# A change to a kernel

A Trainium2 kernel in Tile for eight cores. Each change is traced through the code before it is run; then its result is given, and at the end why.

## The inputs

From the reference program:

~~~python
D_MODEL = 1024
BATCH = 1
SEQ = 512
DEPTH = 4
N_MIXERS = 3
HEAD_DIM = 64
N_HEADS = D_MODEL // HEAD_DIM
Q_BLOCK = 128
NSA_KV_GROUPS = 4
NSA_CMP_LEN = 32
NSA_CMP_STRIDE = 16
NSA_CMP_HIDDEN = 256
NSA_SEL_LEN = 64
NSA_TOP_N = 16
NSA_WINDOW = 512
NSA_IN_DIM = N_HEADS * HEAD_DIM + 6 * NSA_KV_GROUPS * HEAD_DIM + 3 * N_HEADS
SB_IN_DIM = 3 * N_HEADS * HEAD_DIM
SWA_KV_HEADS = 2
SWA_WINDOW = 128
SWA_IN_DIM = (N_HEADS + 2 * SWA_KV_HEADS) * HEAD_DIM
D_FF = 2816
CONV_WIDTH = 3
RMS_EPS = 1e-6
NEG_INF = -1e30
SEL_FORCE = 1e4
N_NSA_LAYERS = (DEPTH + 2) // 3
N_SB_LAYERS = (DEPTH + 1) // 3
N_SWA_LAYERS = DEPTH // 3
kernel_name = "hybrid_nsa_stickbreak_swasink_convffn"
_drawn_inputs = setup_float32
def setup_float32(seed: int = 0) -> dict:
    key = jax.random.key(0)
    ks = jax.random.split(key, 20)
    f32 = jnp.float32
    hd = N_HEADS * HEAD_DIM
    def nrm(k, shape, fan_in):
        return jax.random.normal(k, shape, f32) * fan_in ** -0.5
    return {
        'x': jax.random.normal(ks[0], (BATCH, SEQ, D_MODEL), f32),
        'norm_g': 1.0 + 0.1 * jax.random.normal(ks[1], (DEPTH, 4, D_MODEL), f32),
        'nsa_w_in': nrm(ks[2], (N_NSA_LAYERS, D_MODEL, NSA_IN_DIM), D_MODEL),
        'nsa_cmp_pos': 0.1 * jax.random.normal(ks[3], (N_NSA_LAYERS, 2, NSA_CMP_LEN, HEAD_DIM), f32),
        'nsa_cmp_w1': nrm(ks[4], (N_NSA_LAYERS, 2, NSA_CMP_LEN * HEAD_DIM, NSA_CMP_HIDDEN), NSA_CMP_LEN * HEAD_DIM),
        'nsa_cmp_w2': nrm(ks[5], (N_NSA_LAYERS, 2, NSA_CMP_HIDDEN, HEAD_DIM), NSA_CMP_HIDDEN),
        'nsa_w_out': nrm(ks[6], (N_NSA_LAYERS, hd, D_MODEL), hd),
        'sb_w_in': nrm(ks[7], (N_SB_LAYERS, D_MODEL, SB_IN_DIM), D_MODEL),
        'sb_w_out': nrm(ks[8], (N_SB_LAYERS, hd, D_MODEL), hd),
        'swa_w_in': nrm(ks[9], (N_SWA_LAYERS, D_MODEL, SWA_IN_DIM), D_MODEL),
        'swa_sinks': 0.5 * jax.random.normal(ks[10], (N_SWA_LAYERS, N_HEADS), f32),
        'swa_w_out': nrm(ks[11], (N_SWA_LAYERS, hd, D_MODEL), hd),
        'ffn_w_up': nrm(ks[12], (DEPTH, D_MODEL, 2 * D_FF), D_MODEL),
        'ffn_conv_w': nrm(ks[13], (DEPTH, CONV_WIDTH, 2 * D_FF), CONV_WIDTH),
        'ffn_conv_b': 0.02 * jax.random.normal(ks[14], (DEPTH, 2 * D_FF), f32),
        'ffn_w_down': nrm(ks[15], (DEPTH, D_FF, D_MODEL), D_FF),
    }
def setup_float32(seed=0):
    import zlib
    import numpy as np
    out = dict(_drawn_inputs(seed))
    spreads = {}
    factors = {}
    for name, (base, spread) in spreads.items():
        noise = np.random.default_rng([zlib.crc32(name.encode()), seed]).standard_normal(out[name].shape)
        drawn = base * np.exp(spread * noise) if base else spread * noise
        out[name] = jnp.asarray(drawn.astype(out[name].dtype))
    for name, factor in factors.items():
        out[name] = (out[name] * factor).astype(out[name].dtype)
    return out
def setup_inputs():
    return {k: jnp.asarray(v).astype(jnp.bfloat16) for k, v in setup_float32(0).items()}
~~~

## The kernel

This version passes the check below. Parts that the changes do not touch are left out, as marked.

~~~python
import ml_dtypes
import numpy as np
import concourse.bass as bass
from concourse import mybir
BF = mybir.dt.bfloat16
F32 = mybir.dt.float32
ACTF = mybir.ActivationFunctionType
OP = mybir.AluOpType
AX = mybir.AxisListType
RG = [list(range(8))]
NEG = -1.0e30
D, S, H, DH, FF = 1024, 512, 16, 64, 2816
FC = FF // 8
EPS = 1e-6
JP = [128, 128, 96]
def input_shard_spec():
    return {"x": (None, ("core_a", "core_b", "hbm"), None)}
def _host_tables():
    p = np.arange(128)
    x = np.arange(512)
    ident = np.eye(128, dtype=np.float32)
    pair = (p[:, None] % 64 == p[None, :] % 64).astype(np.float32)
    mdiag = np.where(p[None, :] >= p[:, None], 0.0, NEG)
    mstrict = np.where(p[None, :] > p[:, None], 0.0, NEG)
    mlow = np.where(p[None, :] < p[:, None], 0.0, NEG)
    ntri = np.where(p[:, None] >= p[None, :], -1.0, 0.0)
    n = np.arange(32)
    cmpm = np.where(x[None, :] >= 16 * n[:, None] + 31, 0.0, NEG)
    cmpm[31] = NEG
    cmpm = np.concatenate([cmpm, np.zeros((96, 512))], 0)
    swap = np.roll(ident, 64, 1)
    bfc = np.concatenate([ident, pair, mstrict, mdiag, mlow, ntri, cmpm, swap], 1).astype(np.float32)
    slopes = 2.0 ** (-8.0 * np.arange(1, 17) / 16)
    core = np.zeros((8, 128, 1568), np.float32)
    for c in range(8):
        for hh in range(2):
            s = slopes[2 * c + hh]
            b = np.where(x[None, :] - 384 <= p[:, None], s * (x[None, :] - 384.0), NEG)
            core[c, :, hh * 512:(hh + 1) * 512] = b
            y = np.arange(256)
            dist = 128 + p[:, None] - y[None, :]
            w = np.where((dist >= 0) & (dist < 128), s * (y[None, :] - 128.0), NEG)
            core[c, :, 1056 + hh * 256:1056 + (hh + 1) * 256] = w
            o = 1024 + hh * 16
            for j in range(4):
                core[c, :, o + j] = s * (128 * j + p)
                core[c, :, o + 4 + j] = -s * 128 * j
            core[c, :32, o + 8] = s * (16 * n + 31)
    t = np.arange(512).reshape(4, 128).T
    cb = np.zeros((8, 128, 2, 4, 32), np.float32)
    for c in range(8):
        for hh in range(2):
            s = slopes[2 * c + hh]
            cb[c, :, hh] = np.where(t[:, :, None] >= (16 * n + 31)[None, None, :], s * (16 * n + 31.0)[None, None, :], NEG)
    cb[..., 31] = NEG
    return bfc, core, cb.reshape(8, 128, 256)
def kernel(tc, ins, outs):
    nc = tc.nc
    out = outs[0]
    V, A, P, T, SP = nc.vector, nc.scalar, nc.gpsimd, nc.tensor, nc.sync
    from contextlib import ExitStack
    es = ExitStack()
    with es:
        const = es.enter_context(tc.sbuf_pool(name="const", bufs=1))
        wp = es.enter_context(tc.sbuf_pool(name="wp", bufs=1))
        st = es.enter_context(tc.sbuf_pool(name="st", bufs=1))
        land = es.enter_context(tc.sbuf_pool(name="land", bufs=1))
        psum = es.enter_context(tc.psum_pool(name="psum", bufs=8))
        def ps(shape=None, dt=F32):
            return psum.tile(shape or [128, 512], dt, name="ps", tag="ps")
        def tabset(n):
            A.preload_act_table_set(n)
        A.preload_act_table_set("natural_log_exp_and_others")
        es.enter_context(tc.manual_schedule(engines={mybir.EngineType.SP, mybir.EngineType.PE, mybir.EngineType.Pool, mybir.EngineType.DVE,
                                                   mybir.EngineType.Activation}))
        pid = SP.partition_id()
        bfc_h, core_h, cb_h = _host_tables()
        t_bfc = nc.inline_tensor(bfc_h.astype(ml_dtypes.bfloat16), name="t_bfc")
        t_core = nc.inline_tensor(core_h, name="t_core")
        t_cb = nc.inline_tensor(cb_h, name="t_cb")
        xb = const.tile([128, 512], BF, name="xb")
        for hf in range(2):
            SP.dma_start(out=xb[hf * 64:(hf + 1) * 64, :], in_=ins["x"][0, :, hf * 512:(hf + 1) * 512])
        bfc = const.tile([128, 1408], BF, name="bfc")
        SP.dma_start(out=bfc[:, 0:256], in_=t_bfc[:, 0:256])
        def load_g(l, rows=(0, 4), g=None, eng=SP):
            if g is None:
                g = wp.tile([128, 4, 512], BF, name="g", tag="g", bufs=2)
            for hf in range(2):
                src = ins["norm_g"][l, rows[0]:rows[1], hf * 512:(hf + 1) * 512]
                eng.dma_start(out=g[hf * 64:(hf + 1) * 64, rows[0]:rows[1], :],
                             in_=src.unsqueeze(0).broadcast_to([64, rows[1] - rows[0], 512]))
            return g
        gts = {0: load_g(0, (0, 1), eng=A)}
        ident = bfc[:, 0:128]
        mstrict = bfc[:, 256:384]
        mdiag = bfc[:, 384:512]
        mband = bfc[:, 384:640]
        ntri = bfc[:, 640:768]
        cmpm = bfc[:, 768:1280]
        swap = bfc[:, 1280:1408]
        pair = const.tile([128, 128], F32, name="pair")
        nones = const.tile([128, 512], BF, name="nones")
        V.memset(nones[:], -1.0)
        def warm(n, into=None):
            if n:
                d = ps()[:] if into is None else into
                for _ in range(n):
                    T.matmul(d, lhsT=nones[:, 0:128], rhs=nones[:, 0:d.shape[-1]], start=True, stop=True)
        def wslice(w, c0, n, nm, j=None):
            a = w[j, :, c0] if j is not None else w[:, c0]
            return a.rearrange("(k p) c -> p k c", p=128)
        def load_nsa_in(j):
            w = wp.tile([128, 8, 518], BF, name="w_in", tag="w_in", bufs=1)
            W = ins["nsa_w_in"]
            kv = [1024 + t * 256 + (pid // 2) * 64 for t in range(6)]
            def ld(dst0, src0, n):
                SP.dma_start(out=w[:, :, dst0:dst0 + n],
                             in_=W[j, :, bass.ds(src0, n)].rearrange("(k p) c -> p k c", p=128))
# ... lines 120 to 122 left out
            def inc():
                ld(256, kv[0], 64)
                ld(320, kv[1], 64)
            def late():
                ld(384, kv[3], 64)
                ld(448, kv[5], 64)
                ld(512, 2560 + pid * 6, 6)
# ... lines 130 to 132 left out
            else:
                inc()
            return w
        def load_nsa_cmp(l, what):
            j = 0 if l == 0 else 1
            if what == "pos":
                w1 = wp.tile([128, 32, 256], BF, name="w1", tag="w1", bufs=1)
                w2 = wp.tile([128, 2, 2, 64], BF, name="w2", tag="w2", bufs=1)
                pos = wp.tile([32, 128], BF, name="pos", tag="pos", bufs=1)
                WT["cmp", l] = (w1, w2, pos)
                for c in range(2):
                    SP.dma_start(out=pos[:, c * 64:(c + 1) * 64], in_=ins["nsa_cmp_pos"][j, c])
                for c in range(2):
                    SP.dma_start(out=w2[:, c, :, :], in_=ins["nsa_cmp_w2"][j, c].rearrange("(m p) d -> p m d", p=128))
            else:
                SP.dma_start(out=WT["cmp", l][0][what * 64:(what + 1) * 64, :, :],
                             in_=ins["nsa_cmp_w1"][j, what].rearrange("(l d) h -> d l h", d=64))
        def load_sb_in():
            w = wp.tile([128, 8, 384], BF, name="w_in", tag="w_in", bufs=1)
            for t in range(3):
                SP.dma_start(out=w[:, :, t * 128:(t + 1) * 128],
                             in_=ins["sb_w_in"][0, :, bass.ds(t * 1024 + pid * 128, 128)].rearrange("(k p) c -> p k c", p=128))
            return w
        def load_swa_in():
            w = wp.tile([128, 8, 256], BF, name="w_in", tag="w_in", bufs=1)
            W = ins["swa_w_in"]
            kg = (pid // 4) * 64
            for d0, s0, n in [(0, pid * 128, 128), (128, 1024 + kg, 64), (192, 1152 + kg, 64)]:
                SP.dma_start(out=w[:, :, d0:d0 + n], in_=W[0, :, bass.ds(s0, n)].rearrange("(k p) c -> p k c", p=128))
            return w
        def load_wo(W, j):
            w = wp.tile([128, 8, 1024], BF, name="wo", tag="wo", bufs=1)
            SP.dma_start(out=w[:], in_=W[j].rearrange("(k p) c -> p k c", p=128))
            return w
        def load_up(l):
            w = wp.tile([128, 8, 2, FC], BF, name="wup", tag="wup", bufs=1)
            for gv in range(2):
                SP.dma_start(out=w[:, :, gv, :],
                             in_=ins["ffn_w_up"][l, :, bass.ds(gv * FF + pid * FC, FC)].rearrange("(k p) c -> p k c", p=128))
            return w
        def load_down(l, j, part):
            W = ins["ffn_w_down"][l].rearrange("(r q) c -> q r c", q=FC)
            if part in (None, 0):
                WT[j, l] = wp.tile([128, 8, 1024], BF, name=f"wd{j}", tag=f"wd{j}", bufs=1)
            rs = slice(0, 8) if part is None else slice(part * 4, part * 4 + 4)
            n = JP[j]
            SP.dma_start(out=WT[j, l][0:n, rs, :], in_=W[j * 128:j * 128 + n, rs])
        WT = {}
        gates_n = [0]
        def gate(src, chain):
            gates_n[0] += 1
            t = const.tile([1, 8], src.dtype, name=f"gate{gates_n[0]}")
            SP.dma_start(out=t[0:1, 0:2], in_=src)
            if chain:
                SP.dma_start(out=t[0:1, 4:6], in_=t[0:1, 0:2])
# ... lines 188 to 243 left out
        def run_plan(seg, l, src):
            if plan[seg, l]:
                gate(src, False)
                for what, ll in plan[seg, l]:
                    fetch(what, ll)
        fetch("in", 0)
        core = const.tile([128, 1568], F32, name="core")
        cbt = const.tile([128, 2, 4, 32], F32, name="cbt")
        bm = [core[:, hh * 512:(hh + 1) * 512] for hh in range(2)]
        bsw = [core[:, 1056 + hh * 256:1056 + (hh + 1) * 256] for hh in range(2)]
        col = [core[:, 1024 + hh * 16:1024 + (hh + 1) * 16] for hh in range(2)]
        cp = const.tile([16, 2, FC], BF, name="cp")
        snk = const.tile([128, 2], BF, name="snk")
        sink = const.tile([128, 2], F32, name="sink")
        cpt = const.tile([128, 2, 3, 16], F32, name="cpt")
        def load_core(c0, c1):
            SP.dma_start(out=core[:, c0:c1], in_=t_core[bass.ds(pid, 1), :, c0:c1].rearrange("o p f -> (o p) f"))
        def load_cp():
            for gv in range(2):
                SP.dma_start(out=cp[0:12, gv, :], in_=ins["ffn_conv_w"][:, :, bass.ds(gv * FF + pid * FC, FC)].rearrange("l k c -> (l k) c"))
                SP.dma_start(out=cp[12:16, gv, :], in_=ins["ffn_conv_b"][:, bass.ds(gv * FF + pid * FC, FC)])
            SP.dma_start(out=snk[:], in_=ins["swa_sinks"][0:1, bass.ds(pid * 2, 2)].broadcast_to([128, 2]))
        def conv_params():
            V.tensor_copy(sink[:], snk[:])
            for gv in range(2):
                for j in range(3):
                    n = JP[j]
                    pt = ps([128, 16], BF)
                    T.transpose(pt[0:n, :], cp[:, gv, j * 128:j * 128 + n], ident[0:16, 0:16])
                    V.tensor_copy(cpt[0:n, gv, j, :], pt[0:n, :])
        ag = [[land.tile([128, 8, 2, 64], BF, name=f"ag{k}_{a}") for a in range(4)] for k in range(2)]
        aa = [land.tile([128, 8, 64], BF, name=f"aa{k}") for k in range(2)]
        fa = [[land.tile([128, 8, 64], BF, name=f"fa{k}_{j}") for j in range(3)] for k in range(2)]
# ... lines 277 to 279 left out
        def exchange(dst, src, **kw):
            s = cc.sems[semi[0]]
            semi[0] += 1
            inc = cc.remote_dma_broadcast_einops(dst, src, remote_sem=s, **kw)
            cc.wait_inc(s, inc, acquire=[dst])
        h = st.tile([128, 512], F32, name="h", tag="h", bufs=2)
        P.tensor_copy(h[:], xb[:])
        def small(shape, nm, dt=F32):
            return st.tile(shape, dt, name=nm, tag=nm, bufs=2)
        eps_t = const.tile([128, 1], F32, name="eps_t")
        V.memset(eps_t[:], EPS)
        V.tensor_copy(pair[:], bfc[:, 128:256])
        nag = [0]
        KK = (0, 4, 1, 5, 2, 6, 3, 7)
        def big(nm):
            return st.tile([128, 512], F32, name=nm, tag="y", bufs=5)
        def rstd_row(v):
            pr = ps([128, 64])
            for a in range(2):
                T.matmul(pr[:], lhsT=v[:, a:a + 1].to_broadcast([128, 128]), rhs=pair[:, 0:64], start=(a == 0), stop=(a == 1))
            ln = small([128, 64], "ln64")
            A.activation(ln[:], pr[:], ACTF.Ln, bias=eps_t[:], scale=1.0 / D)
            rs = small([128, 64], "rs64")
            A.activation(rs[:], ln[:], ACTF.Exp, scale=-0.5)
            return rs
        def gather(halves, rs, first=False):
            pts = []
            for a in range(2):
                pt = ps([128, 2, 128], BF)
                for c in range(2):
                    T.transpose(pt[:, c, :], halves[a][:, c * 128:(c + 1) * 128], ident)
                pts.append(pt)
            buf = ag[nag[0] % 2]
            nag[0] += 1
            for a in range(4):
                hs = st.tile([128, 2, 64], BF, name="hs", tag="hs", bufs=8)
                V.tensor_tensor(hs[:], pts[a // 2][:, a % 2].rearrange("p (h t) -> p h t", h=2),
                                rs[:].unsqueeze(1).broadcast_to([128, 2, 64]), OP.mult)
                exchange(buf[a][:], hs[:], repeat="R p k f -> S p R k f")
            if first:
                run_plan("S", 0, hs[0:1, 0, 0:2])
            warm(7)
            return [buf[i // 2][:, :, i % 2, :] for i in range(8)]
        def first_gather(xb, g_ap):
            warm(8)
            ss = small([128, 2], "shh")
            for a in range(2):
                sq_half(xb[:, a * 256:(a + 1) * 256], ss[:, a:a + 1])
            hg = st.tile([128, 512], BF, name="hg", tag="hg", bufs=2)
            V.tensor_tensor(hg[:], xb[:], g_ap, OP.mult)
            rs = rstd_row(ss)
            return ss, gather([hg[:, 0:256], hg[:, 256:512]], rs, first=True)
        NX = {}
        def prep(h, g_pre):
            hG = st.tile([128, 512], F32, name="hG", tag="hG", bufs=1)
            P.tensor_tensor(hG[:], h[:], g_pre, OP.mult)
            NX["hG"] = hG
        def rstd_col(ss):
            pr = ps([128, 1])
            for a in range(2):
                T.matmul(pr[:], lhsT=pair[:], rhs=ss[:, a:a + 1], start=(a == 0), stop=(a == 1))
            ln = small([128, 1], "ln1")
            A.activation(ln[:], pr[:], ACTF.Ln, bias=eps_t[:], scale=1.0 / D)
            rs = small([128, 1], "rs1")
            A.activation(rs[:], ln[:], ACTF.Exp, scale=-0.5)
            return rs
        HALF = [slice(0, 256), slice(256, 512)]
        def sq_half(src, dst):
            junk = st.tile([128, 512], BF, name="sqj", tag="sqj", bufs=1)
            A.activation(junk[:, 0:256], src, ACTF.Square, accum_out=dst)
        def seam(u, h, shh, g_post, g_pre, after, seg):
            hG = NX["hG"]
            warm(2)
            ss, ss2, hu = small([128, 2], "ss2"), small([128, 2], "ssg"), small([128, 2], "hu")
            ug, uG = big("ug"), big("uG")
            junk = st.tile([128, 512], BF, name="mxj", tag="mxj", bufs=2)
            for a, sl in enumerate(HALF):
                sq_half(u[a][:], ss[:, a:a + 1])
                V.tensor_tensor(ug[:, sl], u[a][:], g_post[:, sl], OP.mult)
                P.tensor_tensor(uG[:, sl], ug[:, sl], g_pre[:, sl], OP.mult)
                V.tensor_tensor_reduce(junk[:, 0:256], ug[:, sl], h[:, sl], 2.0, 0.0, OP.mult, OP.add, hu[:, a:a + 1])
                V.tensor_tensor_reduce(junk[:, 256:512], ug[:, sl], ug[:, sl], 1.0, 0.0, OP.mult, OP.add, ss2[:, a:a + 1])
            rs = rstd_col(ss)
            warm(4)
            v1 = small([128, 2], "v1")
            V.scalar_tensor_tensor(v1[:], ss2[:], rs[:], hu[:], OP.mult, OP.add)
            v2 = small([128, 2], "v2")
            V.scalar_tensor_tensor(v2[:], v1[:], rs[:], shh[:], OP.mult, OP.add)
            rs2 = rstd_row(v2)
            t = st.tile([128, 512], BF, name="hg", tag="hg", bufs=2)
            for sl in HALF:
                V.scalar_tensor_tensor(t[:, sl], uG[:, sl], rs[:], hG[:, sl], OP.mult, OP.add)
            hb = gather([t[:, 0:256], t[:, 256:512]], rs2)
            hn = st.tile([128, 512], F32, name="h", tag="h", bufs=2)
            V.scalar_tensor_tensor(hn[:], ug[:], rs[:], h[:], OP.mult, OP.add)
            shn = small([128, 2], "shh")
            for a, sl in enumerate(HALF):
                sq_half(hn[:, sl], shn[:, a:a + 1])
            run_plan(*seg, shn[0:1, 0:2])
            after()
            return hn, shn, hb
        def out_mm(u, lhsT, w, rows, r, a, start, stop):
            for hf in range(2):
                c0 = hf * 512 + a * 256
                T.matmul(u[a][hf * 64:(hf + 1) * 64, :], lhsT=lhsT, rhs=w[0:rows, r, c0:c0 + 256], start=start, stop=stop)
        def proj_pairs(hb, specs):
            os_ = [ps() for _ in specs]
            for part in range(2):
                for o, (fn, n) in zip(os_, specs):
                    for kk in range(part * 4, part * 4 + 4):
                        for r0, lhsT in fn(KK[kk]):
                            T.matmul(o[r0:r0 + lhsT.shape[-1], :], lhsT=lhsT, rhs=hb[kk], start=(kk == 0), stop=(kk == 7))
            return os_
        def cols(w, c0, n):
            return (lambda k: [(0, w[:, k, c0:c0 + n])], n)
        def cols2(w, c0, c1):
            return (lambda k: [(0, w[:, k, c0:c0 + 64]), (64, w[:, k, c1:c1 + 64])], 128)
        def proj_tm(hb, w, c0, n, i, o):
            for kk in range(8):
                for r in range(2):
                    T.matmul(o[r * 64:(r + 1) * 64, :], lhsT=hb[kk][:, 2 * i + r, :], rhs=w[:, KK[kk], c0:c0 + n],
                             start=(kk == 0), stop=(kk == 7))
        WOUT = [16, 16, 16, 16]
        def act_tile(nm, shape, dt=BF, bufs=1):
            return st.tile(shape, dt, name=nm, tag=nm, bufs=bufs)
        def max_cols(Sps, bias, m):
            junk = st.tile([128, 512], BF, name="mxj", tag="mxj", bufs=2)
            n = Sps.shape[-1]
            V.tensor_tensor_reduce(junk[:, 0:n], Sps, bias, 1.0, -1.0e29, OP.add, OP.max, m)
        def out_proj(oT, cnt):
            dst = aa[cnt % 2]
            exchange(dst[:], oT[:], rearrange="R p (S f) -> S p R f", sizes={"f": 64})
            if cnt == 0:
                conv_params()
            run_plan("X", cnt, oT[0:1, 510:512])
            wo = WT["wo", cnt]
            u = [ps([128, 256]) for _ in range(2)]
            warm(WOUT[cnt], u[0][:])
            for a in range(2):
                for r in range(8):
                    out_mm(u, dst[:, r, :], wo, 128, r, a, r == 0, r == 7)
            return u
        def nsa(hb, w, cnt):
            qT = act_tile("qT", [128, 512])
            qsT = act_tile("qsT", [128, 512])
            kT = act_tile("kT", [128, 512])
            cT = act_tile("cT", [128, 512])
            pk, pq = proj_pairs(hb, [cols(w, 128, 128), cols(w, 0, 128)])
            V.tensor_copy(kT[:], pk[:])
            for sl in (slice(256, 512), slice(0, 256)):
                A.mul(qT[:, sl], pq[:, sl], 0.125)
            pc = ps()
            def proj_c(kks):
                for kk in kks:
                    T.matmul(pc[:], lhsT=w[:, KK[kk], 256:384], rhs=hb[kk], start=(kk == 0), stop=(kk == 7))
            def swap_q():
                pqs = ps()
                T.matmul(pqs[:], lhsT=swap, rhs=qT[:], start=True, stop=True)
                A.copy(qsT[:], pqs[:])
            vv = act_tile("vv", [128, 4, 2, 65])
            V.memset(vv[:, :, :, 64:65], 1.0)
            ge = act_tile("ge", [128, 4, 6], F32)
            def vproj(i2):
                pv = ps([128, 2, 256])
                for i in range(2):
                    proj_tm(hb, w, 384, 134, 2 * i2 + i, pv[:, i, 0:134])
                for i in range(2):
                    A.copy(vv[:, 2 * i2 + i, :, 0:64], pv[:, i, 0:128].rearrange("p (b d) -> p b d", b=2))
                A.activation(ge[:, 2 * i2:2 * i2 + 2, :], pv[:, :, 128:134], ACTF.Exp, scale=-1.0)
            hd = {(0, 1): 0, (0, 2): 1, (1, 1): 1, (1, 2): 0}
            qu = [qT, qsT]
            rows = {1: slice(0, 64), 2: slice(64, 128)}
            NM, PT = {}, {}
            SG = ((3,), (0, 2), (1,))
            PG = ((0,), (1, 3), (2,))
            Mx = [small([128, 2, 4], "m8") for _ in range(2)]
            for un in range(2):
                for b in (1, 2):
                    PT[un, b] = [None] * 4
            def s_grp(un, grp):
                sp_ = {b: ps() for b in (1, 2)}
                off = 0
                for i in grp:
                    n = (i + 1) * 128
                    for b in (1, 2):
                        T.matmul(sp_[b][:, off:off + n], lhsT=qu[un][rows[b], i * 128:(i + 1) * 128], rhs=kT[rows[b], 0:n],
                                 start=True, stop=True)
                    off += n
                off = 0
                for i in grp:
                    n = (i + 1) * 128
                    for b in (1, 2):
                        max_cols(sp_[b][:, off:off + n], bm[hd[un, b]][:, 512 - n:512], Mx[un][:, b - 1, i:i + 1])
                    off += n
            def negmax(un):
                nm = small([128, 2, 4], "nm8", BF)
                for b in (1, 2):
                    V.scalar_tensor_tensor(nm[:, b - 1, :], Mx[un][:, b - 1, :], -1.0, col[hd[un, b]][:, 4:8], OP.mult, OP.add)
                NM[un] = nm
            def p_grp_k(un, grp):
                tp = {b: ps() for b in (1, 2)}
                off = 0
                for j in grp:
                    n = 512 - 128 * j
                    for b in (1, 2):
                        T.matmul(tp[b][:, off:off + n], lhsT=kT[rows[b], j * 128:(j + 1) * 128], rhs=qu[un][rows[b], j * 128:512],
                                 start=(off == 0), stop=False, skip_group_check=True)
                    off += n
                return tp
            def p_grp_m(un, grp, tp):
                nm = NM[un]
                off = 0
                for j in grp:
                    n = 512 - 128 * j
                    for b in (1, 2):
                        T.matmul(tp[b][:, off:off + 128], lhsT=ident, rhs=mdiag, start=False, stop=False, skip_group_check=True)
                    for b in (1, 2):
                        for i in range(j, 4):
                            T.matmul(tp[b][:, off + (i - j) * 128:off + (i - j + 1) * 128],
                                     lhsT=nm[:, b - 1, i:i + 1].to_broadcast([128, 128]), rhs=ident, start=False, stop=True,
                                     skip_group_check=True)
                    off += n
                off = 0
                for j in grp:
                    n = 512 - 128 * j
                    for b in (1, 2):
                        pt = st.tile([128, n], BF, name=f"pt{j}", tag=f"pt{j}", bufs=4)
                        A.activation(pt[:], tp[b][:, off:off + n], ACTF.Exp, bias=col[hd[un, b]][:, j:j + 1])
                        PT[un, b][j] = pt
                    off += n
            hid = act_tile("hid", [128, 2, 2, 32])
            def compress_a():
                pos = WT["cmp", cnt][2]
                posT = act_tile("posT", [128, 32], BF)
                pp = ps([128, 32], BF)
                T.transpose(pp[:], pos[:], ident[0:32, 0:32])
                A.copy(posT[:], pp[:])
                flat = act_tile("flat", [128, 32, 31])
                for lo in range(2):
                    win = cT[:, lo * 16:lo * 16 + 496].rearrange("p (n l) -> p l n", l=16)
                    P.tensor_tensor(flat[:, lo * 16:(lo + 1) * 16, :], win,
                                    posT[:, lo * 16:(lo + 1) * 16].unsqueeze(2).broadcast_to([128, 16, 31]), OP.add)
                return flat
            def compress_b(flat):
                w1 = WT["cmp", cnt][0]
                hid_ps = [ps([128, 2, 32]) for _ in range(2)]
                for m in range(2):
                    for l in range(32):
                        for c in range(2):
                            T.matmul(hid_ps[c][:, m, 0:31], lhsT=w1[c * 64:(c + 1) * 64, l, m * 128:(m + 1) * 128],
                                     rhs=flat[c * 64:(c + 1) * 64, l, :], start=(l == 0), stop=(l == 31))
                he = act_tile("he", [128, 2, 2, 32], F32)
                for c in range(2):
                    A.activation(he[:, c, :, 0:31], hid_ps[c][:, :, 0:31], ACTF.Exp, scale=-1.0)
                A.activation(he[:, :, :, 0:31], he[:, :, :, 0:31], ACTF.Ln, bias=1.0)
                A.activation(he[:, :, :, 0:31], he[:, :, :, 0:31], ACTF.Exp, scale=-1.0)
                for c in range(2):
                    V.tensor_tensor(hid[:, c, :, 0:31], hid_ps[c][:, :, 0:31], he[:, c, :, 0:31], OP.mult)
            ckT = act_tile("ckT", [64, 32])
            cv = act_tile("cv", [32, 65])
            V.memset(cv[:, 64:65], 1.0)
            def compress_c():
                w2 = WT["cmp", cnt][1]
                pck = ps([64, 32])
                pcv = ps([32, 64])
                for m in range(2):
                    T.matmul(pck[:, 0:31], lhsT=w2[:, 0, m, :], rhs=hid[:, 0, m, 0:31], start=(m == 0), stop=(m == 1))
                for m in range(2):
                    T.matmul(pcv[0:31, :], lhsT=hid[:, 1, m, 0:31], rhs=w2[:, 1, m, :], start=(m == 0), stop=(m == 1))
                V.tensor_copy(ckT[:, 0:31], pck[:, 0:31])
                V.tensor_copy(cv[0:31, 0:64], pcv[0:31, :])
            def cmp_s():
                m = small([128, 2, 4], "mc")
                sp_ = ps([128, 2, 4, 32])
                for hh in range(2):
                    for i in range(4):
                        T.matmul(sp_[:, hh, i, 0:31], lhsT=qu[hh][0:64, i * 128:(i + 1) * 128], rhs=ckT[:, 0:31], start=True, stop=True)
                sc = small([128, 2, 4, 32], "sc")
                V.tensor_tensor(sc[:, :, :, 0:31], sp_[:, :, :, 0:31], cbt[:, :, :, 0:31], OP.add)
                V.tensor_reduce(m[:], sc[:, :, :, 0:31], axis=AX.X, op=OP.max)
                nm = small([128, 2, 4], "nmc", BF)
                V.tensor_scalar(nm[:], m[:], -1.0e29, -1.0, OP.max, OP.mult)
                NM["c"] = nm
            def cmp_p():
                nm = NM["c"]
                tps = [ps(), ps()]
                for hh in range(2):
                    T.matmul(tps[hh][0:31, :], lhsT=ckT[:, 0:31], rhs=qu[hh][0:64], start=True, stop=False, skip_group_check=True)
                for hh in range(2):
                    tp = tps[hh]
                    T.matmul(tp[0:31, :], lhsT=ident[:, 0:31], rhs=cmpm, start=False, stop=False, skip_group_check=True)
                    for i in range(4):
                        T.matmul(tp[0:31, i * 128:(i + 1) * 128], lhsT=nm[:, hh, i:i + 1].to_broadcast([128, 31]), rhs=ident,
                                 start=False, stop=True, skip_group_check=True)
                for hh in range(2):
                    pt = st.tile([32, 512], BF, name="ptc", tag="ptc", bufs=2)
                    A.activation(pt[0:31, :], tps[hh][0:31, :], ACTF.Exp, bias=col[hh][0:31, 8:9])
                    PT["c", hh] = pt
            proj_c(range(4))
            s_grp(0, SG[0])
            proj_c(range(4, 8))
            A.copy(cT[:], pc[:])
            s_grp(0, SG[1])
            s_grp(0, SG[2])
            swap_q()
            vproj(0)
            negmax(0)
            flat = compress_a()
            s_grp(1, SG[0])
            s_grp(1, SG[1])
            p_grp_m(0, PG[0], p_grp_k(0, PG[0]))
            s_grp(1, SG[2])
            negmax(1)
            p_grp_m(0, PG[1], p_grp_k(0, PG[1]))
            p_grp_m(0, PG[2], p_grp_k(0, PG[2]))
            compress_b(flat)
            p_grp_m(1, PG[0], p_grp_k(1, PG[0]))
            p_grp_m(1, PG[1], p_grp_k(1, PG[1]))
            vproj(1)
            P.tensor_scalar(ge[:], ge[:], 1.0, None, OP.add)
            compress_c()
            cmp_s()
            p_grp_m(1, PG[2], p_grp_k(1, PG[2]))
            prep(NX["h"], gts[cnt][:, 2, :])
            oT = act_tile("oT", [128, 512])
            order = {(0, 1): 0, (0, 2): 1, (1, 2): 0, (1, 1): 1}
            gsel = [slice(1, 6, 4), slice(2, 5, 2), slice(0, 4, 3)]
            ons = {}
            def pv(p, i2):
                O = ps([128, 2, 2, 65])
                for i in (2 * i2, 2 * i2 + 1):
                    if p < 2:
                        for b in (1, 2):
                            for j in range(i + 1):
                                T.matmul(O[:, i % 2, order[p, b], :], lhsT=PT[p, b][j][:, (i - j) * 128:(i - j + 1) * 128],
                                         rhs=vv[:, j, b - 1, :], start=(j == 0), stop=(j == i))
                    else:
                        for hh in range(2):
                            T.matmul(O[:, i % 2, hh, :], lhsT=PT["c", hh][0:31, i * 128:(i + 1) * 128], rhs=cv[0:31, :],
                                     start=True, stop=True)
                cf = small([128, 2, 2], "cf")
                V.scalar_tensor_tensor(cf[:], O[:, :, :, 64], 1e-30, ge[:, 2 * i2:2 * i2 + 2, gsel[p]], OP.max, OP.mult)
                V.reciprocal(cf[:], cf[:])
                on = st.tile([128, 2, 2, 64], BF, name="on", tag="on", bufs=6)
                V.tensor_tensor(on[:], O[:, :, :, 0:64], cf[:].unsqueeze(3).broadcast_to([128, 2, 2, 64]), OP.mult)
                ons[p, i2] = on
            po = [None, None]
            def fin(i2):
                po[i2] = ps([128, 2, 128])
                for i in range(2):
                    for p in (0, 1, 2):
                        T.matmul(po[i2][:, i, :], lhsT=ons[p, i2][:, i].rearrange("p h d -> p (h d)"), rhs=ident,
                                 start=(p == 0), stop=(p == 2))
                A.copy(oT[:, i2 * 256:(i2 + 1) * 256], po[i2][:].rearrange("p i t -> p (i t)"))
            pv(0, 0)
            pv(0, 1)
            cmp_p()
            pv(1, 0)
            pv(1, 1)
            pv(2, 0)
            fin(0)
            pv(2, 1)
            fin(1)
            return out_proj(oT, cnt)
        def sb(hb, w, cnt):
            qT = act_tile("qT", [128, 512])
            kT = act_tile("kT", [128, 512])
            pq, pk = proj_pairs(hb, [cols(w, 0, 128), cols(w, 128, 128)])
            A.mul(qT[:], pq[:], 0.125)
            V.tensor_copy(kT[:], pk[:])
            prep(NX["h"], gts[cnt][:, 2, :])
            v = act_tile("v", [128, 4, 128])
            pv = ps([128, 4, 128])
            for i in range(2):
                proj_tm(hb, w, 256, 128, i, pv[:, i, :])
            hr = [slice(0, 64), slice(64, 128)]
            zs = []
            bigs = [[ps() for _ in range(2)] for _ in range(3)]
# ... lines 658 to 660 left out
            for js in ((1, 3), (2,), (0,)):
                for j in js:
                    for hh in range(2):
                        T.matmul(zs[hh][j], lhsT=kT[hr[hh], j * 128:(j + 1) * 128], rhs=qT[hr[hh], j * 128:512],
                                 start=(j < 3), stop=True, skip_group_check=True)
            for j in (3, 2, 1, 0):
                for hh in range(2):
                    T.matmul(zs[hh][j][:, 0:128], lhsT=ident, rhs=mstrict, start=False, stop=True, skip_group_check=True)
            for i in range(2, 4):
                proj_tm(hb, w, 256, 128, i, pv[:, i, :])
            V.tensor_copy(v[:], pv[:])
            sps = {}
            for j in (3, 2, 1, 0):
                for hh in range(2):
                    s_ = st.tile([128, 512 - 128 * j], BF, name=f"pt{j}", tag=f"pt{j}", bufs=4)
                    A.activation(s_[:], zs[hh][j], ACTF.Softplus)
                    sps[hh, j] = s_
            tabset("natural_log_exp_and_others")
            for j in (3, 2, 1, 0):
                for hh in range(2):
                    zt = zs[hh][j]
                    for jj in range(3, j, -1):
                        T.matmul(zt[:, (jj - j) * 128:], lhsT=nones[:, 0:128], rhs=sps[hh, jj][:], start=False, stop=True, skip_group_check=True)
                for hh in range(2):
                    T.matmul(zs[hh][j], lhsT=ntri, rhs=sps[hh, j][:], start=False, stop=True, skip_group_check=True)
            aT = {}
            for j in range(4):
                for hh in range(2):
                    a_ = st.tile([128, 512 - 128 * j], BF, name=f"pt{j}", tag=f"pt{j}", bufs=4)
                    A.activation(a_[:], zs[hh][j], ACTF.Exp)
                    aT[hh, j] = a_
            po = [ps([128, 256]) for _ in range(2)]
            wt = ps()[:, 0:256]
            SBW = {(0, 0): 3, (0, 1): 4, (1, 2): 2, (1, 3): 1}
# ... lines 695 to 709 left out
        def swa(hb, w, cnt):
# ... lines 711 to 743 left out
            JB = ((0, 3), (1, 2))
# ... lines 745 to 760 left out
            PT = {}
            for grp in ((0,), (1, 2), (3,)):
# ... lines 763 to 768 left out
                for j in grp:
                    b, k = place[j]
                    for hh in range(2):
                        pt = st.tile([128, 512 - 128 * (j % 2)], BF, name=f"pt{j % 2}", tag=f"pt{j % 2}", bufs=4)
# ... lines 773 to 778 left out
            O = [ps([128, 2, 2, 65]) for _ in range(2)]
            ons = []
            for ip in range(2):
# ... lines 782 to 790 left out
                on = st.tile([128, 2, 2, 64], BF, name="on", tag="on", bufs=6)
# ... lines 792 to 798 left out
        def ffn(hb, l, wup):
            dsts = fa[l % 2]
            for j in range(3):
# ... lines 802 to 817 left out
                gT = st.tile([128, 512], BF, name="gT", tag="gT", bufs=2)
# ... lines 819 to 833 left out
        shh, hb = first_gather(xb, gts[0][:, 0, :])
# ... lines 835 to 856 left out
        for a in range(4):
            sl = slice(a * 128, (a + 1) * 128)
            ho = st.tile([128, 128], BF, name="ho", tag="hs", bufs=8)
# ... lines 860 to 867 left out
~~~

## The check

Each version is built for the chip and then run in the instruction-level simulator with its race detector on. The run must end, and the outputs must be finite and agree with the reference within bounds. A version can fail by a data race, a semaphore race, a deadlock, NaN or inf, wrong values, a read of memory that it has not written, or a refusal by the build. The simulator fills memory that was never written with NaN and refuses most reads of bytes that still belong to an earlier tile. Tile gives a tile its slot at its first write; tiles of one tag take their slots in the order in which the code first writes them, while other ready work may be reordered; a deadlock over slots is found when the kernel is built.

## Change 1, to the kernel above

~~~diff
--- before.py
+++ after.py
@@ -25,11 +25,8 @@
     mlow = np.where(p[None, :] < p[:, None], 0.0, NEG)
     ntri = np.where(p[:, None] >= p[None, :], -1.0, 0.0)
     n = np.arange(32)
-    cmpm = np.where(x[None, :] >= 16 * n[:, None] + 31, 0.0, NEG)
-    cmpm[31] = NEG
-    cmpm = np.concatenate([cmpm, np.zeros((96, 512))], 0)
     swap = np.roll(ident, 64, 1)
-    bfc = np.concatenate([ident, pair, mstrict, mdiag, mlow, ntri, cmpm, swap], 1).astype(np.float32)
+    bfc = np.concatenate([ident, pair, mstrict, mdiag, mlow, ntri, swap], 1).astype(np.float32)
     slopes = 2.0 ** (-8.0 * np.arange(1, 17) / 16)
     core = np.zeros((8, 128, 1568), np.float32)
     for c in range(8):
@@ -45,7 +42,6 @@
             for j in range(4):
                 core[c, :, o + j] = s * (128 * j + p)
                 core[c, :, o + 4 + j] = -s * 128 * j
-            core[c, :32, o + 8] = s * (16 * n + 31)
     t = np.arange(512).reshape(4, 128).T
     cb = np.zeros((8, 128, 2, 4, 32), np.float32)
     for c in range(8):
@@ -81,7 +77,7 @@
         xb = const.tile([128, 512], BF, name="xb")
         for hf in range(2):
             SP.dma_start(out=xb[hf * 64:(hf + 1) * 64, :], in_=ins["x"][0, :, hf * 512:(hf + 1) * 512])
-        bfc = const.tile([128, 1408], BF, name="bfc")
+        bfc = const.tile([128, 896], BF, name="bfc")
         SP.dma_start(out=bfc[:, 0:256], in_=t_bfc[:, 0:256])
         def load_g(l, rows=(0, 4), g=None, eng=SP):
             if g is None:
@@ -97,8 +93,7 @@
         mdiag = bfc[:, 384:512]
         mband = bfc[:, 384:640]
         ntri = bfc[:, 640:768]
-        cmpm = bfc[:, 768:1280]
-        swap = bfc[:, 1280:1408]
+        swap = bfc[:, 768:896]
         pair = const.tile([128, 128], F32, name="pair")
         nones = const.tile([128, 512], BF, name="nones")
         V.memset(nones[:], -1.0)
@@ -399,7 +394,7 @@
                 for r in range(2):
                     T.matmul(o[r * 64:(r + 1) * 64, :], lhsT=hb[kk][:, 2 * i + r, :], rhs=w[:, KK[kk], c0:c0 + n],
                              start=(kk == 0), stop=(kk == 7))
-        WOUT = [16, 16, 16, 16]
+        WOUT = [8, 16, 16, 8]
         def act_tile(nm, shape, dt=BF, bufs=1):
             return st.tile(shape, dt, name=nm, tag=nm, bufs=bufs)
         def max_cols(Sps, bias, m):
@@ -536,48 +531,44 @@
                 for c in range(2):
                     V.tensor_tensor(hid[:, c, :, 0:31], hid_ps[c][:, :, 0:31], he[:, c, :, 0:31], OP.mult)
             ckT = act_tile("ckT", [64, 32])
-            cv = act_tile("cv", [32, 65])
+            cv = act_tile("cv", [128, 65])
             V.memset(cv[:, 64:65], 1.0)
+            V.memset(hid[:, :, :, 31:32], 0.0)
             def compress_c():
                 w2 = WT["cmp", cnt][1]
                 pck = ps([64, 32])
-                pcv = ps([32, 64])
+                pcv = ps([128, 64])
                 for m in range(2):
-                    T.matmul(pck[:, 0:31], lhsT=w2[:, 0, m, :], rhs=hid[:, 0, m, 0:31], start=(m == 0), stop=(m == 1))
+                    T.matmul(pck[:], lhsT=w2[:, 0, m, :], rhs=hid[:, 0, m, :], start=(m == 0), stop=(m == 1))
                 for m in range(2):
-                    T.matmul(pcv[0:31, :], lhsT=hid[:, 1, m, 0:31], rhs=w2[:, 1, m, :], start=(m == 0), stop=(m == 1))
-                V.tensor_copy(ckT[:, 0:31], pck[:, 0:31])
-                V.tensor_copy(cv[0:31, 0:64], pcv[0:31, :])
+                    for i in range(4):
+                        T.matmul(pcv[32 * i:32 * i + 32, :], lhsT=hid[:, 1, m, :], rhs=w2[:, 1, m, :], start=(m == 0), stop=(m == 1))
+                V.tensor_copy(ckT[:], pck[:])
+                V.tensor_copy(cv[:, 0:64], pcv[:])
             def cmp_s():
                 m = small([128, 2, 4], "mc")
                 sp_ = ps([128, 2, 4, 32])
                 for hh in range(2):
                     for i in range(4):
-                        T.matmul(sp_[:, hh, i, 0:31], lhsT=qu[hh][0:64, i * 128:(i + 1) * 128], rhs=ckT[:, 0:31], start=True, stop=True)
+                        T.matmul(sp_[:, hh, i, :], lhsT=qu[hh][0:64, i * 128:(i + 1) * 128], rhs=ckT[:], start=True, stop=True)
                 sc = small([128, 2, 4, 32], "sc")
-                V.tensor_tensor(sc[:, :, :, 0:31], sp_[:, :, :, 0:31], cbt[:, :, :, 0:31], OP.add)
-                V.tensor_reduce(m[:], sc[:, :, :, 0:31], axis=AX.X, op=OP.max)
-                nm = small([128, 2, 4], "nmc", BF)
-                V.tensor_scalar(nm[:], m[:], -1.0e29, -1.0, OP.max, OP.mult)
-                NM["c"] = nm
-            def cmp_p():
-                nm = NM["c"]
-                tps = [ps(), ps()]
+                V.tensor_tensor(sc[:], sp_[:], cbt[:], OP.add)
+                V.tensor_reduce(m[:], sc[:], axis=AX.X, op=OP.max)
+                V.tensor_scalar(m[:], m[:], -1.0e29, None, OP.max)
+                V.tensor_tensor(sc[:], sc[:], m[:].unsqueeze(3).broadcast_to([128, 2, 4, 32]), OP.subtract)
+                pe = act_tile("pe", [128, 2, 128])
+                A.activation(pe[:], sc[:].rearrange("p h i n -> p h (i n)"), ACTF.Exp)
+                return pe
+            def cmp_t(pe):
+                pt = ps([128, 2, 128], BF)
                 for hh in range(2):
-                    T.matmul(tps[hh][0:31, :], lhsT=ckT[:, 0:31], rhs=qu[hh][0:64], start=True, stop=False, skip_group_check=True)
-                for hh in range(2):
-                    tp = tps[hh]
-                    T.matmul(tp[0:31, :], lhsT=ident[:, 0:31], rhs=cmpm, start=False, stop=False, skip_group_check=True)
-                    for i in range(4):
-                        T.matmul(tp[0:31, i * 128:(i + 1) * 128], lhsT=nm[:, hh, i:i + 1].to_broadcast([128, 31]), rhs=ident,
-                                 start=False, stop=True, skip_group_check=True)
-                for hh in range(2):
-                    pt = st.tile([32, 512], BF, name="ptc", tag="ptc", bufs=2)
-                    A.activation(pt[0:31, :], tps[hh][0:31, :], ACTF.Exp, bias=col[hh][0:31, 8:9])
-                    PT["c", hh] = pt
-            proj_c(range(4))
+                    T.transpose(pt[:, hh, :], pe[:, hh, :], ident)
+                peT = act_tile("peT", [128, 2, 128])
+                V.tensor_copy(peT[:], pt[:])
+                PT["c"] = peT
+            proj_c(range(3))
             s_grp(0, SG[0])
-            proj_c(range(4, 8))
+            proj_c(range(3, 8))
             A.copy(cT[:], pc[:])
             s_grp(0, SG[1])
             s_grp(0, SG[2])
@@ -594,13 +585,11 @@
             p_grp_m(0, PG[2], p_grp_k(0, PG[2]))
             compress_b(flat)
             p_grp_m(1, PG[0], p_grp_k(1, PG[0]))
-            p_grp_m(1, PG[1], p_grp_k(1, PG[1]))
             vproj(1)
             P.tensor_scalar(ge[:], ge[:], 1.0, None, OP.add)
+            p_grp_m(1, PG[1], p_grp_k(1, PG[1]))
             compress_c()
-            cmp_s()
-            p_grp_m(1, PG[2], p_grp_k(1, PG[2]))
-            prep(NX["h"], gts[cnt][:, 2, :])
+            pe = cmp_s()
             oT = act_tile("oT", [128, 512])
             order = {(0, 1): 0, (0, 2): 1, (1, 2): 0, (1, 1): 1}
             gsel = [slice(1, 6, 4), slice(2, 5, 2), slice(0, 4, 3)]
@@ -615,8 +604,8 @@
                                          rhs=vv[:, j, b - 1, :], start=(j == 0), stop=(j == i))
                     else:
                         for hh in range(2):
-                            T.matmul(O[:, i % 2, hh, :], lhsT=PT["c", hh][0:31, i * 128:(i + 1) * 128], rhs=cv[0:31, :],
-                                     start=True, stop=True)
+                            rw = slice(32 * i, 32 * i + 32)
+                            T.matmul(O[:, i % 2, hh, :], lhsT=PT["c"][rw, hh, :], rhs=cv[rw, :], start=True, stop=True, tile_position=(32 * i, 0))
                 cf = small([128, 2, 2], "cf")
                 V.scalar_tensor_tensor(cf[:], O[:, :, :, 64], 1e-30, ge[:, 2 * i2:2 * i2 + 2, gsel[p]], OP.max, OP.mult)
                 V.reciprocal(cf[:], cf[:])
@@ -632,13 +621,15 @@
                                  start=(p == 0), stop=(p == 2))
                 A.copy(oT[:, i2 * 256:(i2 + 1) * 256], po[i2][:].rearrange("p i t -> p (i t)"))
             pv(0, 0)
+            p_grp_m(1, PG[2], p_grp_k(1, PG[2]))
+            prep(NX["h"], gts[cnt][:, 2, :])
             pv(0, 1)
-            cmp_p()
+            cmp_t(pe)
+            pv(2, 0)
+            pv(2, 1)
             pv(1, 0)
             pv(1, 1)
-            pv(2, 0)
             fin(0)
-            pv(2, 1)
             fin(1)
             return out_proj(oT, cnt)
         def sb(hb, w, cnt):
~~~

### Trace

1. The diff, hunk by hunk.
 - Host tables: `cmpm` leaves `bfc`, and column `o + 8` of `core` stays zero.
 - `bfc` goes from 1408 to 896 columns. `swap` moves to 768:896.
 - `WOUT` becomes `[8, 16, 16, 8]`, which is the count of warm matmuls into `u[0]`.
 - `cv` grows to 128 partitions. A memset zeroes column 31 of `hid`.
 - `compress_c` writes `pck` over 32 columns, and `pcv` as four copies on 128 partitions.
 - `cmp_s` works on 32 columns, subtracts the max and writes `pe` by Exp. `cmp_p`, with `ptc`, `nmc` and two PSUM tiles, goes. `cmp_t` transposes `pe` into `peT`.
 - `proj_c` is split 3/5 instead of 4/4.
 - `vproj(1)` and the `ge` add move before `p_grp_m(1, PG[1], ...)`. PG[2] of unit 1 and `prep` move after `pv(0, 0)`.
 - `pv` with p = 2 reads `PT["c"][rw, hh, :]` and `cv[rw, :]` with `tile_position=(32 * i, 0)`. The order of the `pv` calls changes.

2. Constants. The concatenation is ident, pair, mstrict, mdiag, mlow, ntri, swap: 7 × 128 = 896. That is the new tile width, and the first six keep their columns. `swap` at 768:896 is the seventh block. The DMA that loads columns from 256 up is left out, so its bound cannot be read. The removed `cmpm` and `col[hh][0:31, 8:9]` have no reader left in the printed code. The table part closes as far as it is printed.

3. `WOUT`. `warm(8, u[0][:])` writes `u[0]` with `start=True`. `out_mm` then begins each half with `r == 0` as start, which overwrites. The count has no effect on values.

4. Is column 31 of `hid` written before `compress_c` reads it? `V.memset(hid[:, :, :, 31:32], 0.0)` runs when `nsa` reaches it, before the call of `compress_b(flat)`. `compress_b` writes 0:31 of both c and both m on all 128 partitions. So `hid[:, 0, m, :]` is full. In the second NSA layer the memset is the first write of the single slot, and the earlier tile's last readers are in an earlier layer. Closed.

5. `compress_c`. `pck` is 64 × 32 with start at m = 0, and all of it is written before `V.tensor_copy(ckT[:], pck[:])`. For `pcv`, m = 0 writes partitions 0-31, 32-63, 64-95 and 96-127 with start, and m = 1 adds. Does the start for i = 1 clear the bits for i = 0? The Trainium skill's PSUM page gives the zero region as the bank times the quadrants written, so four quadrants are four independent groups. Each is a column tile at 32i with full K = 128. Different column tiles may write one bank on disjoint partitions. The start at partition 96 is one of the four allowed. Whether the builder derives that column tile unaided is not printed. The data closes.

6. `cv` is complete: 0:64 from `pcv`, column 64 from the memset, on all 128 partitions. Row 32i + n holds compressed value n for every i.

7. `cmp_s`. The matmuls write eight blocks of 32 fp32 columns, 1 KiB in one bank, each starting and stopping at once, so cleared bits destroy nothing. All use rows 0:64. `sc` is fully written by the add. For a wholly masked token sc is about -1e30, m becomes -1e29, the difference is -9e29 and Exp gives 0. For token 31, only n = 0 survives and its difference is 0. Column 31 has `ckT` zero and `cbt` set by `cb[..., 31] = NEG`, so its exponential is 0. The bias s(16n+31) is within `cbt`. The load of `cbt` is left out. Softmax values agree with the old path, since normalisation by column 64 removes the max. No infinity appears.

8. `cmp_t`. `pe[t, hh, 32i+n]` transposes to `pt[32i+n, hh, t]`, a BF tile of 512 bytes per partition, even counts at unit step. The second transpose clears bits only, not data. `peT` is therefore indexed correctly: rows 32i to 32i+31 belong to token block i.

9. Slots. `on` has six buffers, and six tiles are written before `fin(0)`: (0,0), (0,1), (2,0), (2,1), (1,0), (1,1). Exactly six fit, and `fin` frees them. `pt2` has four buffers for two units by two b; unit 1 takes slots three and four when PG[2] runs late, and no reader of the earlier ones has to be waited on. In `pv(0, 0)` only unit 0 is read, before PG[2] of unit 1. PSUM tiles `tp`, `O`, `pt` each get evacuated by instructions that follow directly. `ptc` gave back 2 KiB and `bfc` 1 KiB, against 1 KiB for `pe` and `peT`. No cycle is visible.

10. Moved reads. `ge` is complete for `i2 = 1` after `vproj(1)`, before any `pv`. `NX["hG"]` is written by `prep` before the seam reads it. `pc` accumulates over kk 0-2, then 3-7, while `s_grp` uses other banks. `PT["c"]` is set by `cmp_t(pe)` before `pv(2, 0)`. Closed.

11. The remaining line is `T.matmul(O[:, i % 2, hh, :], lhsT=PT["c"][rw, hh, :], rhs=cv[rw, :], start=True, stop=True, tile_position=(32 * i, 0))`. In `pv(2, 0)`, i = 0 and i = 1 run. `O = ps([128, 2, 2, 65])` is 260 fp32, 1040 bytes, one bank. The order issued is (i=0, hh=0), (0,1) at row tile 0, then (1,0), (1,1) at row tile 32. All four write 128 partitions, so all four quadrants, of the same bank. In `pv(2, 1)` the row tiles are 64 and 96, again in one `O`. Columns are disjoint: 0-64, 65-129, 130-194, 195-259.

12. Does anything order the second pair after the first? K = 32 at different row groups lets the matmuls run concurrently; the tensor engine page puts their starts about 4 ns apart. The PSUM page says different row tiles cannot access one PSUM bank at the same time and that software must synchronise. It reports a `PSUM_COLLISION` for exactly two such writes into one bank × quadrant, whatever the columns. Are there waits between them? Both operands, `peT` and `cv`, are ready before (0,0), and `O` belongs to the same tile, so no semaphore falls between (0,1) and (1,0). Dependency tracking leaves two TensorE instructions to queue order, which does not cover row tiles. The hazard stays open.

13. Do other printed places have this pattern? `s_grp` and `p_grp_k` split rows 0:64 and 64:128 between `sp_[1]` and `sp_[2]`, or `tp[1]` and `tp[2]`. `compress_b` uses `hid_ps[c]` per row half, and `sb` uses `zs[hh]`. Each row half has its own bank, and the old `cmp_p` path kept rows 0:31 for every i. The new `pv` is the first printed place that puts two row tiles of one tiling mode in one bank.

14. Weighing. Values, coverage and slots hold on the printed lines. The one definite fault is the unsynchronised pair of row tiles in each `O` of p = 2, met in `pv(2, 0)` of the first NSA layer on every schedule, because nothing can separate the matmuls. It would show as a PSUM bank conflict. The uncertain part is whether the check models it; an unaccepted column position at 96 is a lesser risk. The forecast is a data race.

Verdict before the run: it fails with a data race (chance of passing: 30 in 100).

### Result

The version failed with a data race.

~~~text
concourse.bass_interp.WorkerRaceCondition: Worker process crashed during simulation: 1 (exit code 1), 2 (exit code 1), 3 (exit code 1), 4 (exit code 1), 5 (exit code 1), 6 (exit code 1), 7 (exit code 1), 8 (exit code 1)
Worker 1 raised bass_rust.PsumBankConflict: PSUM bank conflict (core 0): PE WRITE(ps_762) and the earlier PE WRITE(ps_762) both use PSUM bank 6, partitions 0-31, and nothing orders them: the earlier instruction is PE instruction #736 and engine PE is only synchronized with PE instructions through #732. PSUM collision: two Tensor Engine matmuls from different row tiles (stationary operands at SBUF partitions 0 and 32, tiling mode 32x128) write the same PSUM bank quadrant (partitions 0-127 and 0-127) without ordering. The PE array runs different row tiles of one tiling mode concurrently; on trn2 [cut]
Prior Instruction I-764 :  PE Matmult out=[dt.float32@ps_762_set+65:[[260, 128], [1, 65]]] in=[dt.bfloat16@cv_277_set:[[65, 32], [1, 65]], dt.bfloat16@peT_760_set+128:[[256, 32], [1, 128]]] start_tensor_calc=True stop_tensor_calc=True tile_size=(32, 128) tile_position=(0, 0) ldweights=False  layer=timed_kernel
Current Instruction I-765 :  PE Matmult out=[dt.float32@ps_762_set+130:[[260, 128], [1, 65]]] in=[dt.bfloat16@cv_277_set+2080:[[65, 32], [1, 65]], dt.bfloat16@peT_760_set+8192:[[256, 32], [1, 128]]] start_tensor_calc=True stop_tensor_calc=True tile_size=(32, 128) tile_position=(32, 0) ldweights=False  layer=timed_kernel
Prior Instruction Traceback:
File "kernel.py", line 830, in kernel
u = nsa(hb, WT["in", l], l)
File "kernel.py", line 628, in nsa
pv(2, 0)
File "kernel.py", line 608, in pv
T.matmul(O[:, i % 2, hh, :], lhsT=PT["c"][rw, hh, :], rhs=cv[rw, :], start=True, stop=True, tile_position=(32 * i, 0))
Current Instruction Trac
~~~

## Trying a fix

Steps 11 and 12 found this: I-764 is `(i=0, hh=1)` at SBUF partition 0, offset 65; I-765 is `(i=1, hh=0)` at partition 32, offset 130. Both write `ps_762`, bank 6. Each row tile needs its own PSUM tile; step 13 lists no second printed place.

~~~diff
--- before.py
+++ after.py
@@ -596,5 +596,6 @@
             ons = {}
             def pv(p, i2):
-                O = ps([128, 2, 2, 65])
+                Os = [ps([128, 2, 2, 65]) for _ in range(2 if p == 2 else 1)]
+                O = Os[0]
                 for i in (2 * i2, 2 * i2 + 1):
                     if p < 2:
@@ -606,10 +607,13 @@
                         for hh in range(2):
                             rw = slice(32 * i, 32 * i + 32)
-                            T.matmul(O[:, i % 2, hh, :], lhsT=PT["c"][rw, hh, :], rhs=cv[rw, :], start=True, stop=True, tile_position=(32 * i, 0))
+                            T.matmul(Os[i % 2][:, i % 2, hh, :], lhsT=PT["c"][rw, hh, :], rhs=cv[rw, :], start=True, stop=True, tile_position=(32 * i, 0))
                 cf = small([128, 2, 2], "cf")
-                V.scalar_tensor_tensor(cf[:], O[:, :, :, 64], 1e-30, ge[:, 2 * i2:2 * i2 + 2, gsel[p]], OP.max, OP.mult)
+                on = st.tile([128, 2, 2, 64], BF, name="on", tag="on", bufs=6)
+                n = 2 // len(Os)
+                for k, Ok in enumerate(Os):
+                    V.scalar_tensor_tensor(cf[:, k:k + n], Ok[:, k:k + n, :, 64], 1e-30, ge[:, 2 * i2 + k:2 * i2 + k + n, gsel[p]], OP.max, OP.mult)
                 V.reciprocal(cf[:], cf[:])
-                on = st.tile([128, 2, 2, 64], BF, name="on", tag="on", bufs=6)
-                V.tensor_tensor(on[:], O[:, :, :, 0:64], cf[:].unsqueeze(3).broadcast_to([128, 2, 2, 64]), OP.mult)
+                for k, Ok in enumerate(Os):
+                    V.tensor_tensor(on[:, k:k + n], Ok[:, k:k + n, :, 0:64], cf[:, k:k + n].unsqueeze(3).broadcast_to([128, n, 2, 64]), OP.mult)
                 ons[p, i2] = on
             po = [None, None]
~~~

Row tiles 0 and 32, then 64 and 96, now write separate live PSUM tiles, and within one tile both heads share a row tile. Each evacuation reads only written columns. The p = 2 calls hold two of eight slots, with readers issued at once, so a slot deadlock is improbable. The remaining risk is a value or ordering fault that the early stop hid, or a rejected view of width one. Chance of passing: 84 in 100.

The patched version passed the check.

The run confirms that one PSUM tile per row tile ends the conflict and that nothing hidden behind it fails the check; the patched version was not run on a chip. The patch cures the fault: the row tiles may still overlap, without an added wait. Each p = 2 call takes one more PSUM slot, with half of each tile unused, and two more Vector instructions. A PSUM tile for each row tile is one cure and not the only one: a wait between the two row tiles would also satisfy the rule. The printed lines show no other place to mend.

## Why change 1 failed

The deciding rule is on the PSUM page of the Trainium skill: different row tiles may not access one bank at the same time, and software must order them. Queue order does not. Before the change the contraction rows stayed at 0:31 for every i, so one row tile did all these writes. The fault is real on the chip too: the page reports error 1004 at four or more fp32 columns per matmul.

The trace in hindsight. The forecast was right, and steps 11 and 12 decided it.

Step 12 overstates one point. It says that the page reports a `PSUM_COLLISION` for two such writes "whatever the columns", but the page gives the error at four or more fp32 columns per matmul and silently wrong sums at one or two. With 65 columns per matmul the conclusion stands.

Steps 2 and 7 leaned on left-out loads of `bfc` beyond column 256 and of `cbt`, and step 13 on the placement of `zs` in `sb`, which is also left out. The result settles step 14's doubt whether the check models row tiles. The patched version keeps the four `pcv` writes and passes, so step 5's doubt about the column tile at 96 is settled for the build and simulator.

To carry over. When a change slices the contraction rows of matmuls into different row tiles of one tiling mode, check whether two of them write the same PSUM bank and quadrant with no wait or explicit drain between, since disjoint columns and queue order do not protect them.
